# A change to a kernel

A Trainium2 kernel in raw Bass. Each change is traced through the code before it is run; then its result is given, and at the end why.

## The inputs

From the reference program:

~~~python
D_MODEL = 2048
BATCH = 1
SEQ = 256
DEPTH = 2
HEAD_DIM = 64
DIFF_HEADS = 8
DIFF_QK = 2 * DIFF_HEADS * HEAD_DIM
DIFF_V_DIM = 2 * HEAD_DIM
DIFF_V = DIFF_HEADS * DIFF_V_DIM
Q_BLOCK = 128
SWA_Q_HEADS = 16
SWA_KV_HEADS = 2
SWA_GROUP = SWA_Q_HEADS // SWA_KV_HEADS
SWA_WINDOW = 128
SWA_BLOCK = 128
SWA_Q = SWA_Q_HEADS * HEAD_DIM
SWA_KV = SWA_KV_HEADS * HEAD_DIM
EVEN_SPLITS = [DIFF_QK, DIFF_QK, DIFF_V, SWA_Q, SWA_KV, SWA_KV]
EVEN_IN = sum(EVEN_SPLITS)
MIX_WIDTH = DIFF_V + SWA_Q
LRU_WIDTH = D_MODEL
LRU_BLOCKS = 8
LRU_BLOCK_DIM = LRU_WIDTH // LRU_BLOCKS
CONV_WIDTH = 4
LRU_C = 8.0
D_FF = 4 * D_MODEL
N_EVEN = (DEPTH + 1) // 2
N_ODD = DEPTH // 2
EPS = 1e-6
DEPTH_2 = 1
ATTN_WIDTH = D_MODEL // 2
SSM_WIDTH = D_MODEL - ATTN_WIDTH
HEAD_DIM_2 = 128
N_HEADS = ATTN_WIDTH // HEAD_DIM_2
ROT_DIM = HEAD_DIM_2 // 4
ROPE_THETA = 500000.0
DILATED_PATTERNS = ((128, 1), (512, 4), (2048, 16))
ATT_BLOCK = 128
SSM_GROUP = 16
SSM_STATE = 64
DT_MIN = 1e-3
def setup_inputs(seed=0):
    out = dict(first_inputs(seed))
    for name, value in second_inputs(seed + 1).items():
        if name != "x":
            out[name + "_2"] = value
    return out
def setup_inputs(seed=0):
    import zlib
    import numpy as np
    out = dict(_drawn_inputs(seed))
    spreads = {}
    factors = {'even_sinks': 3.428,
     'odd_gate_b': 8.0,
     'norm1_g_2': 8.0,
     'a_re_2': 64.0,
     'a_im_2': 57.04,
     'log_dt_2': 64.0,
     'b_re_2': 64.0,
     'b_im_2': 64.0,
     'c_re_2': 64.0,
     'c_im_2': 64.0,
     'b_glu_2': 28.19,
     'norm2_g_2': 7.657,
     'final_g_2': 7.766}
    for name, (base, spread) in spreads.items():
        noise = np.random.default_rng([zlib.crc32(name.encode()), seed]).standard_normal(out[name].shape)
        drawn = base * np.exp(spread * noise) if base else spread * noise
        out[name] = __import__('jax').numpy.asarray(drawn.astype(out[name].dtype))
    for name, factor in factors.items():
        out[name] = (out[name] * factor).astype(out[name].dtype)
    return out
~~~

## The kernel

This version passes the check below. Parts that the changes do not touch are left out, as marked.

~~~python
from collections import namedtuple
from contextlib import ExitStack, contextmanager
import math
import numpy as np
import concourse.bass as bass
from concourse import mybir
F32 = mybir.dt.float32
F32R = mybir.dt.float32r
ALU = mybir.AluOpType
ACT = mybir.ActivationFunctionType
AX_X = mybir.AxisListType.X
P = 128
SEQ = 256
M = SEQ // P
D = 2048
KT = D // P
CH = 512
KU = 2
UNIT = KU * CH
NCH = D // CH
RAW_SLOTS, RING, AHEAD = 8, 4, 3
# ... lines 22 to 32 left out
STAGES = (("post_mix_g", 0), ("post_mlp_g", 0), ("post_mix_g", 1), ("post_mlp_g", 1))
# ... lines 34 to 36 left out
SEMAPHORES = {
# ... lines 38 to 58 left out
    "half_free_dve": "vector has read a chunk's first token tile out of PSUM",
    "psum_free_act": "scalar has read a chunk out of its PSUM pair",
    "psum_free_dve": "vector has read a chunk out of its PSUM pair",
    "staged": "vector: a chunk is staged for its turn (squared, gelu or rotary applied)",
    "turned": "tensor: a staged chunk, or a part of x, is turned in PSUM",
    "split_hi": "scalar: the hi part of turned features is written",
    "split_done": "vector: their lo part too, the turned PSUM is free",
    "squared": "scalar: sums of squares of a chunk, or of a token tile of it, are written, tmp is free",
    "tot_ready": "vector: the tokens' sums of squares are added up",
    "root_ready": "scalar: root of the mean square + eps",
    "rs_ready": "vector: its reciprocal, the stage's rms factors",
    "gain_loaded": "a chunk of a gain is on all partitions (16 a chunk)",
    "gain_used": "vector: it is multiplied in",
    "x_ready": "vector: a chunk of the residual stream (of a token tile, in a lead with a norm) is up to date",
    "out_ready_dve": "vector: the first half of the features of a token tile is normed",
    "out_ready_act": "scalar: the second half",
    "gelu_a": "scalar: the square, and then the sigmoid, of a gelu",
    "gelu_b": "vector: the sigmoid's argument",
    "lam_dot": "vector: the dot products of lambda's vectors",
    "lam_exp": "scalar: exp of lambda's products, or exp(-|lru lambda|)",
    "a_scores": "tensor: scores of an item of the first layer's attention",
# ... lines 80 to 154 left out
    "d_hi": "scalar: its hi part",
    "d_lo": "vector: its lo part, the bank is free",
    "act_step": "scalar: one instruction's output is there for its next",
    "dve_step": "the same for vector",
    "pool_step": "the same for gpsimd",
}
# ... lines 161 to 166 stand in the diff
        self.n, self.turn, self.stride, self.evacuated_by = {}, None, {}, None
    def add(self, name, k=1):
        self.n[name] = self.n.get(name, 0) + k
        return self.at(name)
    def any(self, name, back=0):
        return self.n.get(name, 0) > back
    def at(self, name, back=0):
        value = self.n.get(name, 0) - back
        return value if self.turn is None or not self.stride.get(name) else self.turn * self.stride[name] + value
    @contextmanager
    def loop(self, turn, trips, **stride):
        before = dict(self.n)
# ... lines 179 to 185 left out
def build(nc, i, out):
# ... lines 187 to 197 left out
    with ExitStack() as ctx:
        base = 18688
        K = 1024
        def at(name, offset, shape, dt=F32):
            return nc.alloc_sbuf_tensor_at(name, [P] + shape, dt, offset=base + int(offset * K))
# ... lines 203 to 205 left out
        xt_h, xt_l = at("xt_h", 64, [KT, SEQ], F32R), at("xt_l", 80, [KT, SEQ], F32R)
        ht_h, ht_l = at("ht_h", 96, [KT, SEQ], F32R), at("ht_l", 112, [KT, SEQ], F32R)
        xres, acc = at("xres", 128, [M, D]), at("acc", 144, [M, D])
# ... lines 209 to 215 stand in the diff
        sink = at("sink", 174.5, [16])
        small = at("small", 174.5625, [N_SMALL])
# ... lines 218 to 245 left out
        pair = [ctx.enter_context(nc.psum_tensor(f"pair{k}", [P, M, CH], F32)) for k in range(2)]
        turn_ps = ctx.enter_context(nc.psum_tensor("turn_ps", [P, 4, SEQ], F32))
        misc_ps = ctx.enter_context(nc.psum_tensor("misc_ps", [P, 2, CH], F32))
# ... lines 249 to 251 left out
        sems = {name: ctx.enter_context(nc.semaphore(name)) for name in SEMAPHORES}
        SS, SSX, TOT, ROOT, RPOST, RS, LAM = 0, 8, 16, 18, 20, 22, 24
        LAMS, MAXN, SUMS, RSUM, ESINK, SUB = 26, 32, 36, 40, 48, 64
        eps_col, nsink, unused = stat[:, 127:128], stat[:, 128:144], stat[:, 144:145]
        def st(a, n=1):
            return stat[:, a:a + n]
# ... lines 258 to 292 left out
        class Program:
# ... lines 294 to 308 left out
            setup = chunk = gates = s5_params = glu = final = mix_at = heads_at = prepare = split_window = nothing
            def turn_slot(self, prev, units):
                return (4 if prev.kind in ("gelu", "rope") else min(3, units - 2)) if prev else -1
            def lead_psum(self, k):
                if k % 3 == 0:
# ... lines 314 to 319 stand in the diff
                self.T.add(self.HALF[self.BY[kind]])
        class Sync(Program):
            def setup(self):
                sp = self.eng
                for dst, src in (
                    (xres[:], x_in),
# ... lines 326 to 339 left out
                ):
                    sp.dma_start(dst, src).then_inc(sems["loaded"], 16)
# ... lines 342 to 353 left out
                ):
                    sp.dma_start(dst, src).then_inc(sems["params_loaded"], 16)
# ... lines 356 to 363 left out
            def chunk(self, kind, w, units=8, width=CH, lead=None, slot=None, prep=None, **_):
                src, t0, col0 = w
                if lead and lead.kind == "post":
                    self.T.add("x_ready", len(TILES))
                cols = slice(col0, col0 + width) if isinstance(col0, int) else bass.ds(col0, width)
# ... lines 369 to 382 left out
                    self.eng.wait_ge(sems["x_ready"], self.T.at("x_ready"))
# ... lines 384 to 426 left out
                    self.eng.wait_ge(sems["x_ready"], self.T.at("x_ready"))
# ... lines 428 to 452 left out
            def final(self):
                for m in range(M):
                    for half, who in enumerate(("out_ready_dve", "out_ready_act")):
                        self.eng.wait_ge(sems[who], self.T.add(who))
                        cols = slice(half * D // 2, (half + 1) * D // 2)
                        self.eng.dma_start(out_v[:, m, cols], acc[:, m, cols]).then_inc(sems["stored"], 16)
                self.eng.wait_ge(sems["stored"], 16 * 2 * M)
        class Scalar(Program):
# ... lines 461 to 471 left out
            def convs(self, n):
                for _ in range(n):
                    self.conv()
            def conv(self):
                T, u = self.T, self.T.n.get("unit", 0)
                if T.turn is None and u == UNITS:
                    return
                slot, r = u % RAW_SLOTS, u % RING
                self.eng.wait_ge(sems[f"raw{slot}"], T.add(f"raw{slot}", 16))
                if T.turn is not None or u >= RING:
                    self.eng.wait_ge(sems["unit_used"], T.at("unit", RING - 1))
                nc.scalar.activation(hi[:, r], raw[:, slot], ACT.Copy).then_inc(sems["hi_ready"], 1)
                T.add("unit")
            def evac(self, kind, ps, m, dst=None, width=CH):
                T, by = self.T, self.BY[kind]
                if m == 0:
                    self.half_chunk(kind)
                else:
                    T.add(by)
                if by == "psum_free_act":
                    if m == 0:
                        self.eng.wait_ge(sems["turned"], T.at("turned"))
                        if kind == "gelu":
                            self.eng.wait_ge(sems["staged"], T.at("staged"))
                        self.eng.wait_ge(sems["half_used"], T.at("half_used"))
                    else:
                        self.eng.wait_ge(sems["unit_used"], T.at("pe"))
                    func = {"relu2": ACT.Relu, "silu": ACT.Silu}.get(kind, ACT.Copy)
                    if kind == "kv":
                        for c, to in ((0, stg[:, m, 0:P]), (P, v_swa[:, m])):
                            nc.scalar.activation(to, ps[:, m, c:c + P], ACT.Copy, scale=st(RS + m))
                        for c in range(2):
                            a = nc.scalar.activation(stg[:, m, P + 64 * c:P + 64 * c + 64],
                                                     ps[:, m, 64 - 64 * c:128 - 64 * c], ACT.Copy, scale=st(RS + m))
                    else:
                        to = stg[:, m, 0:width] if dst is None else dst[:, m]
                        a = nc.scalar.activation(to, ps[:, m, 0:width], func, scale=st(RS + m))
                    a.then_inc(sems[by if m else self.HALF[by]], 1)
                if m == 0:
                    return
                if kind == "gelu":
                    self.eng.wait_ge(sems[by], T.at(by))
                    nc.scalar.activation(tmp[:], stg[:], ACT.Square).then_inc(sems["gelu_a"], 1)
                    T.add("gelu_a")
                if kind in ("relu2", "rope"):
                    T.add("staged")
            def gelu_finish(self):
                T = self.T
                self.eng.wait_ge(sems["gelu_b"], T.add("gelu_b"))
                nc.scalar.activation(tmp[:], tmp[:], ACT.Sigmoid).then_inc(sems["gelu_a"], 1)
                T.add("gelu_a")
                T.add("staged")
            def square_sums(self, n, final=False):
                if final:
                    self.eng.wait_ge(sems["x_ready"], self.T.add("x_ready"))
                self.eng.wait_ge(sems["psum_free_dve"], self.T.at("psum_free_dve"))
# ... lines 528 to 534 stand in the diff
            def split(self, to):
                T = self.T
                T.add("turned")
                if to[0] == "conv":
                    self.eng.wait_ge(sems["turned"], T.at("turned"))
                    self.eng.wait_ge(sems["split_done"], T.at("split_done"))
# ... lines 541 to 547 left out
                elif to[0] is not None:
                    self.eng.wait_ge(sems["turned"], T.at("turned"))
                    nc.scalar.activation(to[0], turn_ps[:], ACT.Copy).then_inc(sems["split_hi"], 1)
                    T.add("split_hi")
                T.add("split_done")
            def split_conv(self, to):
                T, done = self.T, "conv_done" if to[0] == "conv" else "lru_z"
                self.eng.wait_ge(sems[done], T.add(done))
                nc.scalar.activation(ht_h[:, to[1]:to[1] + 4], conv_o[:], ACT.Copy).then_inc(sems["split_hi"], 1)
                T.add("split_hi")
            def chunk(self, kind, w, units=8, width=CH, prev=None, lead=None, to=None, dst=None, n=0, ss=True,
                      more=False, final=False, gate=None, lru=None, constant=False, slot=None, slot1=None, prep=None, bank=0,
                      stage=None, tail=False, **_):
                T, ps = self.T, pair[bank]
# ... lines 562 to 569 left out
                else:
                    at = self.turn_slot(prev, units)
                    for j in range(units - AHEAD if tail else units):
# ... lines 573 to 575 left out
                        if prep is not None:
                            self.prepare(prep, j)
                            if tail and j == 4:
                                self.prepare(prep, 6)
                        if slot is not None:
                            self.mix_at(slot + j)
                        if slot1 is not None:
                            self.heads_at(slot1 + j)
# ... lines 584 to 594 stand in the diff
                            self.split_conv(prev.to)
                        if j == 0 and prev and prev.kind == "gelu":
                            self.gelu_finish()
# ... lines 598 to 611 left out
                if kind in self.TURNED:
                    return Pending(kind, ps, to, width)
                if kind in ("add", "set") and (ss or final):
                    if more:
                        self.unsquared = n
# ... lines 617 to 625 stand in the diff
                    self.convs((0, 1, 2, 4)[n])
                if lead.kind in ("first", "plain"):
                    self.root(D)
                    self.eng.wait_ge(sems["rs_ready"], self.T.add("rs_ready"))
            def post_lead(self, lead):
                T = self.T
                T.n["x_base"] = T.n.get("x_ready", 0)
                T.add("x_ready", len(TILES))
                self.out_square(0)
                self.tile_root(0)
# ... lines 636 to 661 stand in the diff
            def out_square(self, m):
# ... lines 663 to 678 stand in the diff
                                     ).then_inc(sems["root_ready"], 1)
                self.T.add("root_ready")
            def tile_hi(self, lead, p, m):
                T, src, tok = self.T, self.lead_psum(TILES.index((p, m))), slice(m * P, (m + 1) * P)
                for h in range(2):
                    self.eng.wait_ge(sems["turned"], T.add("turned"))
                    for k in range(2):
                        t = 4 * p + 2 * h + k
                        c = lead.gain_col + t
                        a = nc.scalar.activation(lead.x_hi[:, t, tok], src[h][:, k], ACT.Copy, scale=col[:, c:c + 1])
                    a.then_inc(sems["split_hi"], 1)
                    T.add("split_hi")
                    T.add("split_done")
            def root(self, width):
                self.eng.wait_ge(sems["tot_ready"], self.T.add("tot_ready"))
                ins = nc.scalar.activation(st(ROOT, M), st(TOT, M), ACT.Sqrt, scale=1.0 / width, bias=eps_col)
                ins.then_inc(sems["root_ready"], 1)
                self.T.add("root_ready")
            def part(self, lead, n):
                kind, c0, _, th, _ = lead
                T = self.T
                self.eng.wait_ge(sems["turned"], T.add("turned"))
                src = self.part_psum(n)
                for half in range(2):
# ... lines 703 to 708 left out
                    a.then_inc(sems["split_hi"], 1)
# ... lines 710 to 713 left out
                if kind in ("first", "plain"):
                    if T.any("squared"):
                        self.eng.wait_ge(sems["squared"], T.at("squared"))
                    for m in range(M):
                        a = nc.scalar.activation(tmp[:, m], xres[:, m, n * CH:(n + 1) * CH], ACT.Square,
                                                 accum_out=st(SSX + 4 * m + n))
                    a.then_inc(sems["squared"], 1)
# ... lines 721 to 734 left out
            def gate(self, c, g):
                T, ps = self.T, (pair[1], misc_ps)[g]
# ... lines 737 to 834 left out
            def prepare(self, g, j):
                if j == 3 and g < 8:
# ... lines 837 to 842 left out
                    for ri in range(2):
                        turned = pair[1][:, 1, ri * P:(ri + 1) * P].rearrange("p (j h q) -> p j h q", h=2, q=16)
                        to = c_out[:, ri].rearrange("p (j h q) -> p j h q", h=2, q=16)
                        for h in range(2):
                            half = slice(64 * h, 64 * h + 64)
                            a = nc.scalar.activation(to[half, :, h], turned[half, :, h], ACT.Copy,
                                                     scale=1.0 - 2.0 * ri)
# ... lines 850 to 952 left out
                self.eng.wait_ge(sems["rs_ready"], self.T.add("rs_ready"))
# ... lines 954 to 956 left out
        class Vector(Program):
# ... lines 958 to 969 left out
            def convs(self, n):
                for _ in range(n):
                    self.conv()
            def conv(self):
                T, u = self.T, self.T.n.get("unit", 0)
                if T.turn is None and u == UNITS:
                    return
                slot, r = u % RAW_SLOTS, u % RING
                self.eng.wait_ge(sems["hi_ready"], T.at("unit", -1))
                nc.vector.tensor_tensor(lo[:, r], raw[:, slot], hi[:, r].bitcast(F32),
                                        ALU.subtract).then_inc(sems["lo_ready"], 1)
                T.add("unit")
            def evac(self, kind, ps, m, dst=None, width=CH, pe=None):
                T, by = self.T, self.BY[kind]
                if m == 0:
                    self.half_chunk(kind)
                else:
                    T.add(by)
                if by == "psum_free_act":
                    if m == 0:
                        return
                    if kind == "relu2":
                        self.eng.wait_ge(sems[by], T.at(by))
                        nc.vector.tensor_tensor(stg[:], stg[:], stg[:], ALU.mult).then_inc(sems["staged"], 1)
                        T.add("staged")
                    elif kind == "gelu":
                        self.eng.wait_ge(sems["gelu_a"], T.add("gelu_a"))
                        ins = nc.vector.tensor_scalar(tmp[:], tmp[:], GELU_3, GELU_1, ALU.mult, ALU.add)
                        ins.then_inc(sems["dve_step"], 1)
                        self.eng.wait_ge(sems["dve_step"], T.add("dve_step"))
                        nc.vector.tensor_tensor(tmp[:], tmp[:], stg[:], ALU.mult).then_inc(sems["gelu_b"], 1)
                        T.add("gelu_b")
                    elif kind == "rope":
                        self.rope()
                    return
                if m == 0:
                    if kind == "up":
                        self.eng.wait_ge(sems["psum_free_act"], T.at("psum_free_act"))
                    self.eng.wait_ge(sems["half_used"], T.at("half_used"))
                else:
                    self.eng.wait_ge(sems["unit_used"], pe or T.at("pe"))
                if kind == "up":
                    a = nc.vector.scalar_tensor_tensor(stg[:, m], ps[:, m], st(RS + m), stg[:, m], ALU.mult, ALU.mult)
                elif kind == "set":
                    a = nc.vector.tensor_copy(dst[:, m], ps[:, m])
                else:
                    a = nc.vector.tensor_tensor(dst[:, m], ps[:, m], dst[:, m], ALU.add)
                a.then_inc(sems[by if m else self.HALF[by]], 1)
# ... lines 1018 to 1020 left out
                nc.vector.tensor_tensor(stg[:], stg[:], tmp[:], ALU.mult).then_inc(sems["staged"], 1)
# ... lines 1022 to 1036 left out
                ins.then_inc(sems["staged"], 1)
# ... lines 1038 to 1044 left out
                    self.eng.wait_ge(sems["turned"], T.at("turned"))
# ... lines 1046 to 1052 left out
                    self.eng.wait_ge(sems["turned"], T.at("turned"))
# ... lines 1054 to 1056 left out
                    self.eng.wait_ge(sems["turned"], T.at("turned"))
                    a = nc.vector.tensor_copy(to[1], turn_ps[:, 0:to[1].shape[1]])
                else:
                    self.eng.wait_ge(sems["split_hi"], T.add("split_hi"))
                    a = nc.vector.tensor_tensor(to[1], turn_ps[:], to[0].bitcast(F32), ALU.subtract)
                a.then_inc(sems["split_done"], 1)
# ... lines 1063 to 1080 left out
                self.eng.wait_ge(sems["split_hi"], T.add("split_hi"))
                nc.vector.tensor_tensor(ht_l[:, t0:t0 + 4], conv_o[:], ht_h[:, t0:t0 + 4].bitcast(F32),
                                        ALU.subtract).then_inc(sems["split_done"], 1)
            def chunk(self, kind, w, units=8, width=CH, prev=None, lead=None, to=None, dst=None, n=0, ss=True,
                      more=False, final=False, gate=None, lru=None, constant=False, slot=None, slot1=None, bank=0,
                      stage=None, tail=False, **_):
                T, ps = self.T, pair[bank]
# ... lines 1088 to 1135 left out
            def lead(self, lead):
# ... lines 1137 to 1141 left out
                self.convs(2)
                self.lo_part(lead, 3)
                self.convs(4)
                if kind in ("first", "plain"):
                    self.eng.wait_ge(sems["squared"], self.T.add("squared", 4))
# ... lines 1147 to 1161 stand in the diff
                self.tile_factor(1)
                self.residual(0, 1)
# ... lines 1164 to 1184 stand in the diff
                nc.vector.tensor_reduce(st(TOT + m), st(SS + 4 * m, 4), AX_X, ALU.add).then_inc(sems["tot_ready"], 1)
                T.add("tot_ready")
            def tile_factor(self, m):
                T = self.T
                self.eng.wait_ge(sems["root_ready"], T.add("root_ready"))
                nc.vector.reciprocal(st(RPOST + m), st(ROOT + m)).then_inc(sems["dve_step"], 1)
                self.eng.wait_ge(sems["dve_step"], T.add("dve_step"))
            def apply_gain(self, n):
# ... lines 1193 to 1206 stand in the diff
                T, src, tok = self.T, self.lead_psum(TILES.index((p, m))), slice(m * P, (m + 1) * P)
                T.add("turned", 2)
                for h in range(2):
                    self.eng.wait_ge(sems["split_hi"], T.add("split_hi"))
                    for k in range(2):
                        t = 4 * p + 2 * h + k
                        c = lead.gain_col + t
                        a = nc.vector.scalar_tensor_tensor(lead.x_lo[:, t, tok], src[h][:, k], col[:, c:c + 1],
                                                           lead.x_hi[:, t, tok].bitcast(F32), ALU.mult, ALU.subtract)
                    a.then_inc(sems["split_done"], 1)
                    T.add("split_done")
            def norm_factor(self, sums, dst, tell=None):
                T = self.T
                nc.vector.tensor_reduce(st(TOT, M), st(sums, 8).rearrange("p (m n) -> p m n", m=M), AX_X,
                                        ALU.add).then_inc(sems["tot_ready"], 1)
                T.add("tot_ready")
                self.eng.wait_ge(sems["root_ready"], T.add("root_ready"))
                ins = nc.vector.reciprocal(st(dst, M), st(ROOT, M))
                if tell:
                    ins.then_inc(sems[tell], 1)
                    T.add(tell)
                else:
                    ins.then_inc(sems["dve_step"], 1)
                    self.eng.wait_ge(sems["dve_step"], T.add("dve_step"))
            def residual(self, p, m):
# ... lines 1232 to 1240 stand in the diff
                T.add("turned")
                for half in range(2):
                    self.eng.wait_ge(sems["split_hi"], T.add("split_hi"))
                    t = 4 * n + 2 * half
                    if c0 is None:
                        a = nc.vector.tensor_tensor(tl[:, t:t + 2], src[:, 2 * half:2 * half + 2],
# ... lines 1247 to 1252 left out
                    a.then_inc(sems["split_done"], 1)
                    T.add("split_done")
            def lru_constant(self):
# ... lines 1256 to 1265 left out
                nc.vector.reciprocal(z[4], z[3]).then_inc(sems["dve_step"], 1)
# ... lines 1267 to 1540 left out
            def glu_product(self, n):
                half = n // 2
# ... lines 1543 to 1554 left out
            def item_bias(self, k):
# ... lines 1556 to 1563 left out
                src = misc_ps[:, b].rearrange("p (s c) -> p s c", s=2)[:, :, 0:keys]
# ... lines 1565 to 1570 left out
            def item_probs(self, k):
# ... lines 1572 to 1581 left out
                nc.vector.tensor_reduce(st(SUMS + q, 2), pb, AX_X, ALU.add).then_inc(sems["dve_step"], 1)
                self.eng.wait_ge(sems["dve_step"], T.add("dve_step"))
                nc.vector.reciprocal(st(r, 2), st(SUMS + q, 2)).then_inc(sems["d_probs"], 1)
# ... lines 1585 to 1592 left out
            def item_lo(self, k):
# ... lines 1594 to 1596 left out
                nc.vector.tensor_tensor(xt_l[:, t:t + 2, tok], turn_ps[:, 2:4, 0:P],
                                        xt_h[:, t:t + 2, tok].bitcast(F32), ALU.subtract).then_inc(sems["d_lo"], 1)
            def gained(self, n):
                T, cols = self.T, slice(n * CH, (n + 1) * CH)
                self.eng.wait_ge(sems["psum_free_dve"], T.at("psum_free_dve"))
                nc.vector.tensor_tensor(xres[:, :, cols], xres[:, :, cols], acc[:, :, cols], ALU.add
                                        ).then_inc(sems["x_ready"], 1)
                self.eng.wait_ge(sems["x_ready"], T.add("x_ready"))
# ... lines 1605 to 1611 stand in the diff
                self.eng.wait_ge(sems["squared"], T.at("squared"))
                self.norm_factor(SSX, RS, "rs_ready")
                self.eng.wait_ge(sems["rs_ready"], T.at("rs_ready"))
                for m in range(M):
                    y = acc[:, m, 0:D // 2]
                    nc.vector.tensor_scalar(y, y, st(RS + m), None, ALU.mult).then_inc(sems["out_ready_dve"], 1)
        class Tensor(Program):
# ... lines 1619 to 1656 left out
            def turn(self, prev):
                self.eng.wait_ge(sems[self.STAGED[prev.kind]], self.T.at(self.STAGED[prev.kind]))
                self.eng.wait_ge(sems["split_done"], self.T.at("split_done"))
# ... lines 1660 to 1664 left out
                a.then_inc(sems["turned"], 1)
                self.T.add("turned")
                self.T.add("split_done")
            def chunk(self, kind, w, x=None, units=8, width=CH, prev=None, lead=None, to=None, n=0, x_tiles=None,
                      slot=None, slot1=None, prep=None, bank=0, ready=None, tail=False, **_):
                T, ps = self.T, pair[bank]
# ... lines 1671 to 1676 left out
                post = lead is not None and lead.kind == "post"
# ... lines 1678 to 1685 left out
                for group in groups:
                    whole = len(group) == 1
                    for m in range(1 if whole else M):
                        if m and 0 in group:
                            self.other_half_free()
                        for j in group:
                            if j == at and m == 0:
                                self.turn(prev)
                            if j == units - end and m == 0 and prev and kind in ("add", "set"):
# ... lines 1695 to 1702 stand in the diff
                                self.turn_tile(0)
                            self.part_wait(ready, j, m)
                            self.unit(x, ps, self.tile(x_tiles, width, j), j == 0, j == units - 1, width,
# ... lines 1706 to 1713 stand in the diff
                                if slot1 is not None:
                                    self.heads_at(slot1 + j)
                        if not whole and m == 0:
                            T.n["unit"] -= len(group)
                    if not whole:
# ... lines 1719 to 1725 left out
                if tail:
                    self.turn_tile(1)
                self.half_chunk(kind)
                self.last_by = self.BY[kind]
                T.add(self.last_by)
                if kind in ("relu2", "gelu", "rope"):
# ... lines 1732 to 1739 stand in the diff
                    T.n["lead_base"], T.n["x_base"] = T.n["split_done"], T.n.get("x_ready", 0)
                self.eng.wait_ge(sems["x_ready"], T.n["x_base"] + k + 1)
                self.eng.wait_ge(sems["split_done"], T.n["lead_base"] + (2 * k - 4 if k >= 3 else 0))
                to = self.lead_psum(k)
                for h in range(2):
                    for e in range(2):
                        c = p * CH + (2 * h + e) * P
                        a = nc.tensor.transpose(to[h][:, e], xres[:, m, c:c + P], ident[:])
                    a.then_inc(sems["turned"], 1)
                T.add("turned", 2)
                T.add("split_done", 2)
                T.add("x_ready")
            def tile(self, x_tiles, width, j):
                return x_tiles[j] if x_tiles else UNIT // width * j
            def lead_wait(self, lead, j):
                if lead:
                    self.eng.wait_ge(sems["split_done"], self.T.n["lead_base"] + 1 + j)
# ... lines 1757 to 1770 left out
            def turn_part(self, lead, n):
# ... lines 1772 to 1774 left out
                if n >= 2:
                    self.eng.wait_ge(sems["split_done"], T.n["lead_base"] + 2 * (n - 1))
                elif n == 0:
                    if T.any("split_done"):
                        self.eng.wait_ge(sems["split_done"], T.at("split_done"))
# ... lines 1780 to 1784 left out
                src = xres
# ... lines 1786 to 1790 left out
                a.then_inc(sems["turned"], 1)
                T.add("turned")
                T.add("split_done", 2)
            def gates(self, c):
                T = self.T
                self.eng.wait_ge(sems["split_done"], T.at("split_done"))
                if c:
                    self.eng.wait_ge(sems["gate_free"], 2 * c)
                for g in range(2):
                    ps, r = (pair[1], misc_ps)[g], T.n["unit"] % RING
# ... lines 1801 to 1826 left out
            def head_scores(self, k):
# ... lines 1828 to 1830 left out
                    self.eng.wait_ge(sems["split_done"], self.T.at("split_done"))
                if k:
                    self.eng.wait_ge(sems["a_biased"], k)
                for s in range(2):
                    half = slice(64 * s, 64 * s + 64)
# ... lines 1836 to 1841 left out
            def head_turn(self, k):
# ... lines 1843 to 1849 left out
                src, heads = (scores, 2) if kind == "window" else (probs, 1)
# ... lines 1851 to 1881 left out
                    self.eng.wait_ge(sems["split_done"], self.T.at("split_done"))
# ... lines 1883 to 1930 left out
                    self.eng.wait_ge(sems["split_done"], self.T.at("split_done"))
# ... lines 1932 to 1964 left out
                    self.eng.wait_ge(sems["split_done"], self.T.at("split_done"))
# ... lines 1966 to 1977 left out
                    self.eng.wait_ge(sems["split_done"], self.T.at("split_done"))
# ... lines 1979 to 2132 left out
                    self.eng.wait_ge(sems["x_ready"], T.add("x_ready", len(TILES)))
# ... lines 2134 to 2194 left out
        def mlp_group(e, w1, w2, g, lead=None, params=False, prep=False, stage=None):
# ... lines 2196 to 2215 left out
        def swiglu_group(e, g, hidden, lead=None, last=False):
# ... lines 2217 to 2243 left out
                e.chunk("add", (w_even_out, 0, n * CH), x=XT, x_tiles=(0, 2, 4, 6), units=4, dst=acc_cols(n), n=n,
                        more=n < NCH - 1, slot1=OUT_DIFF + 4 * n, ready="diff" if n == 0 else None, stage=0,
                        tail=n == NCH - 1)
# ... lines 2247 to 2332 left out
~~~

## The check

Each version is built for the chip and then run in the instruction-level simulator with its race detector on. The run must end, and the outputs must be finite and agree with the reference within bounds. A version can fail by a data race, a semaphore race, a deadlock, NaN or inf, wrong values, a read of memory that it has not written, or a refusal by the build. The simulator fills memory that was never written with NaN and refuses most reads of bytes that still belong to an earlier tile.

## Change 1, to the kernel above

~~~diff
--- before.py
+++ after.py
@@ -161,6 +161,7 @@
 N_LOADS, N_PARAM_LOADS = 15, 9
 Lead = namedtuple("Lead", "kind gain_col parts x_hi x_lo")
 TILES = ((0, 0), (1, 0), (0, 1), (1, 1), (2, 0), (2, 1), (3, 0), (3, 1))
+LATE = {2: 8, 3: 10}
 Pending = namedtuple("Pending", "kind ps to width")
 class Tally:
     def __init__(self):
@@ -209,7 +210,7 @@
         stg, tmp = at("stg", 160, [M, CH]), at("tmp", 164, [M, CH])
         col = at("col", 168, [3 * P])
         ident = at("ident", 169.5, [P])
-        gain = at("gain", 170, [CH])
+        gains = [at("gain", 170, [CH])[:], tmp[:, 1]]
         stat = at("stat", 172, [256])
         lamv = at("lamv", 173, [4, 64])
         subg = at("subg", 174, [1])
@@ -314,6 +315,9 @@
                     return [turn_ps[:, 2 * h].rearrange("p (k s) -> p k s", s=P) for h in range(2)]
                 ps = (pair[1], misc_ps)[k % 3 - 1]
                 return [ps[:, h, 0:SEQ].rearrange("p (k s) -> p k s", s=P) for h in range(2)]
+            def late_psum(self, p):
+                return [ps.rearrange("p (k s) -> p k s", s=SEQ)
+                        for ps in ((pair[1], misc_ps)[p - 2][:, 0], (pair[1], misc_ps)[p - 2][:, 1])]
             HALF = {"psum_free_act": "half_free_act", "psum_free_dve": "half_free_dve"}
             def half_chunk(self, kind):
                 self.T.add("half_used")
@@ -528,7 +532,7 @@
                 self.eng.wait_ge(sems["squared"], self.T.at("squared"))
                 src, sums = (xres, SSX) if final else (acc, SS)
                 for m in range(M):
-                    a = nc.scalar.activation(tmp[:, m], src[:, m, n * CH:(n + 1) * CH], ACT.Square,
+                    a = nc.scalar.activation(stg[:, m], src[:, m, n * CH:(n + 1) * CH], ACT.Square,
                                              accum_out=st(sums + 4 * m + n))
                 a.then_inc(sems["squared"], 1)
                 self.T.add("squared")
@@ -584,11 +588,13 @@
                         if j == (0 if units == 4 else 1) and self.unsquared is not None:
                             self.square_sums(self.unsquared, final)
                             self.unsquared = None
-                        if j == (4 if units == 8 else 0 if tail else 1) and stage is not None:
-                            name, l = STAGES[stage]
-                            self.load_gain(4 * stage + n, i[name][l, n * CH:(n + 1) * CH])
-                        if j == 3 and final:
-                            self.load_gain(16 + n, i["final_g_2"][n * CH:(n + 1) * CH])
+                        if j == (4 if units == 8 else 1) and stage is not None and n < NCH - 1:
+                            for k in ((0, 1) if n == 0 else (n + 1,)):
+                                name, l = STAGES[stage]
+                                self.load_gain(4 * stage + k, i[name][l, k * CH:(k + 1) * CH])
+                        if j == 3 and final and n < NCH - 1:
+                            for k in ((0, 1) if n == 0 else (n + 1,)):
+                                self.load_gain(16 + k, i["final_g_2"][k * CH:(k + 1) * CH])
                         if j == at:
                             self.split(prev.to)
                         if j == at + 2 and prev and prev.to[0] in ("conv", "lru"):
@@ -617,9 +623,11 @@
                     else:
                         self.square_sums(n, final)
             def load_gain(self, q, src):
-                if q:
-                    self.eng.wait_ge(sems["gain_used"], q)
-                nc.scalar.dma_start(gain[:], src.partition_broadcast(P)).then_inc(sems["gain_loaded"], 16)
+                if q >= 2:
+                    self.eng.wait_ge(sems["gain_used"], q - 1)
+                if q % 2:
+                    self.eng.wait_ge(sems["staged"], self.T.at("staged"))
+                nc.scalar.dma_start(gains[q % 2], src.partition_broadcast(P)).then_inc(sems["gain_loaded"], 16)
             def lead(self, lead):
                 for n in range(4):
                     self.part(lead, n)
@@ -636,26 +644,20 @@
                 self.convs(2)
                 self.tile_hi(lead, 0, 0)
                 self.conv()
+                self.out_square(1)
                 self.tile_hi(lead, 1, 0)
-                self.out_square(1)
                 self.tile_root(1)
                 self.conv()
                 self.tile_hi(lead, 0, 1)
                 self.tile_hi(lead, 1, 1)
-                for p, m in TILES[0:4]:
-                    self.x_square(p, m)
+                self.x_square(0, 0)
                 self.conv()
-                self.tile_hi(lead, 2, 0)
-                self.tile_hi(lead, 2, 1)
-                self.conv()
-                self.tile_hi(lead, 3, 0)
-                self.tile_hi(lead, 3, 1)
-                self.conv()
-                self.x_square(2, 0)
-                self.x_square(2, 1)
-                self.conv()
-                self.x_square(3, 0)
-                self.x_square(3, 1)
+                self.x_square(0, 1)
+                self.late_hi(lead, 2)
+                self.convs(3)
+                self.late_hi(lead, 3)
+                self.x_square(1, 0)
+                self.x_square(1, 1)
                 self.convs(2)
                 self.root(D)
                 self.eng.wait_ge(sems["rs_ready"], T.add("rs_ready"))
@@ -663,16 +665,27 @@
                 T, free = self.T, ("half_free_dve", "psum_free_dve")[m]
                 self.eng.wait_ge(sems[free], T.at(free))
                 self.eng.wait_ge(sems["squared"], T.at("squared"))
-                nc.scalar.activation(tmp[:, m], acc[:, m, 3 * CH:4 * CH], ACT.Square, accum_out=st(SS + 4 * m + 3)
+                nc.scalar.activation(stg[:, m], acc[:, m, 3 * CH:4 * CH], ACT.Square, accum_out=st(SS + 4 * m + 3)
                                      ).then_inc(sems["squared"], 1)
                 T.add("squared")
-            def x_square(self, p, m):
-                T = self.T
-                self.eng.wait_ge(sems["x_ready"], T.n["x_base"] + TILES.index((p, m)) + 1)
+            def x_square(self, half, m):
+                T, w = self.T, 2 * CH
+                self.eng.wait_ge(sems["x_ready"], T.n["x_base"] + TILES.index((2 * half + 1, m)) + 1)
                 self.eng.wait_ge(sems["squared"], T.at("squared"))
-                nc.scalar.activation(tmp[:, m], xres[:, m, p * CH:(p + 1) * CH], ACT.Square,
-                                     accum_out=st(SSX + 4 * m + p)).then_inc(sems["squared"], 1)
+                nc.scalar.activation(stg[:].rearrange("p m n -> p (m n)"), xres[:, m, half * w:(half + 1) * w], ACT.Square,
+                                     accum_out=st(SSX + 4 * m + half)).then_inc(sems["squared"], 1)
                 T.add("squared")
+            def late_hi(self, lead, p):
+                T, src = self.T, self.late_psum(p)
+                for h in range(2):
+                    self.eng.wait_ge(sems["turned"], T.add("turned"))
+                    for k in range(2):
+                        t = 4 * p + 2 * h + k
+                        c = lead.gain_col + t
+                        a = nc.scalar.activation(lead.x_hi[:, t], src[h][:, k], ACT.Copy, scale=col[:, c:c + 1])
+                    a.then_inc(sems["split_hi"], 1)
+                    T.add("split_hi")
+                    T.add("split_done")
             def tile_root(self, m):
                 self.eng.wait_ge(sems["tot_ready"], self.T.add("tot_ready"))
                 nc.scalar.activation(st(ROOT + m), st(TOT + m), ACT.Sqrt, scale=1.0 / D, bias=eps_col
@@ -1147,15 +1160,15 @@
                     self.norm_factor(SSX, RS, "rs_ready")
             def post_lead(self, lead):
                 T = self.T
+                self.tile_gain(0)
                 self.sum_squares(0)
-                self.tile_gain(0)
                 self.tile_factor(0)
                 self.residual(0, 0)
                 self.residual(1, 0)
                 self.conv()
                 self.tile_lo(lead, 0, 0)
+                self.evac(*self.unread)
                 self.conv()
-                self.evac(*self.unread)
                 self.tile_lo(lead, 1, 0)
                 self.sum_squares(1)
                 self.conv()
@@ -1164,21 +1177,26 @@
                 self.conv()
                 self.residual(1, 1)
                 self.tile_lo(lead, 0, 1)
+                self.residual(2, 0)
                 self.tile_lo(lead, 1, 1)
-                self.residual(2, 0)
                 self.residual(2, 1)
                 self.conv()
-                self.tile_lo(lead, 2, 0)
-                self.tile_lo(lead, 2, 1)
+                self.late_lo(lead, 2)
                 self.tile_gain(1)
                 self.residual(3, 0)
+                self.residual(3, 1)
+                self.convs(2)
+                self.late_lo(lead, 3)
                 self.conv()
-                self.residual(3, 1)
-                self.tile_lo(lead, 3, 0)
-                self.tile_lo(lead, 3, 1)
-                self.convs(4)
-                self.eng.wait_ge(sems["squared"], T.add("squared", len(TILES)))
-                self.norm_factor(SSX, RS, "rs_ready")
+                self.eng.wait_ge(sems["squared"], T.add("squared", 4))
+                halves = st(SSX, 8).rearrange("p (m n) -> p m n", m=M)[:, :, 0:2]
+                nc.vector.tensor_reduce(st(TOT, M), halves, AX_X, ALU.add).then_inc(sems["tot_ready"], 1)
+                T.add("tot_ready")
+                self.conv()
+                self.eng.wait_ge(sems["root_ready"], T.add("root_ready"))
+                nc.vector.reciprocal(st(RS, M), st(ROOT, M)).then_inc(sems["rs_ready"], 1)
+                T.add("rs_ready")
+                self.conv()
             def sum_squares(self, m):
                 T = self.T
                 self.eng.wait_ge(sems["squared"], T.add("squared"))
@@ -1193,14 +1211,15 @@
                 T, cols = self.T, slice(n * CH, (n + 1) * CH)
                 self.eng.wait_ge(sems["squared"], T.at("squared"))
                 self.eng.wait_ge(sems["gain_loaded"], T.add("gain_loaded", 16))
-                nc.vector.tensor_tensor(acc[:, :, cols], acc[:, :, cols], gain[:].unsqueeze(1).to_broadcast([P, M, CH]),
+                nc.vector.tensor_tensor(acc[:, :, cols], acc[:, :, cols], gains[n % 2].unsqueeze(1).to_broadcast([P, M, CH]),
                                         ALU.mult).then_inc(sems["gain_used"], 1)
                 T.add("gain_used")
             def tile_gain(self, m):
                 T, part = self.T, acc[:, m, 3 * CH:4 * CH]
                 if m == 0:
                     self.eng.wait_ge(sems["gain_loaded"], T.add("gain_loaded", 16))
-                a = nc.vector.tensor_tensor(part, part, gain[:], ALU.mult)
+                    self.eng.wait_ge(sems["half_free_dve"], T.at("half_free_dve"))
+                a = nc.vector.tensor_tensor(part if m else tmp[:, 0], part, gains[1], ALU.mult)
                 a.then_inc(sems["gain_used" if m else "dve_step"], 1)
                 T.add("gain_used" if m else "dve_step")
             def tile_lo(self, lead, p, m):
@@ -1232,9 +1251,22 @@
                 T, cols = self.T, slice(p * CH, (p + 1) * CH)
                 if (p, m) == (3, 1):
                     self.eng.wait_ge(sems["gain_used"], T.at("gain_used"))
-                nc.vector.scalar_tensor_tensor(xres[:, m, cols], acc[:, m, cols], st(RPOST + m), xres[:, m, cols],
+                out = tmp[:, 0] if (p, m) == (3, 0) else acc[:, m, cols]
+                nc.vector.scalar_tensor_tensor(xres[:, m, cols], out, st(RPOST + m), xres[:, m, cols],
                                                ALU.mult, ALU.add).then_inc(sems["x_ready"], 1)
                 T.add("x_ready")
+            def late_lo(self, lead, p):
+                T, src = self.T, self.late_psum(p)
+                T.add("turned", 2)
+                for h in range(2):
+                    self.eng.wait_ge(sems["split_hi"], T.add("split_hi"))
+                    for k in range(2):
+                        t = 4 * p + 2 * h + k
+                        c = lead.gain_col + t
+                        a = nc.vector.scalar_tensor_tensor(lead.x_lo[:, t], src[h][:, k], col[:, c:c + 1],
+                                                           lead.x_hi[:, t].bitcast(F32), ALU.mult, ALU.subtract)
+                    a.then_inc(sems["split_done"], 1)
+                    T.add("split_done")
             def lo_part(self, lead, n):
                 _, c0, _, th, tl = lead
                 T, src = self.T, Scalar.part_psum(self, n)
@@ -1605,7 +1637,7 @@
                 T.add("squared")
                 self.eng.wait_ge(sems["gain_loaded"], T.add("gain_loaded", 16))
                 nc.vector.tensor_tensor(acc[:, :, cols], xres[:, :, cols],
-                                        gain[:].unsqueeze(1).to_broadcast([P, M, CH]), ALU.mult
+                                        gains[n % 2].unsqueeze(1).to_broadcast([P, M, CH]), ALU.mult
                                         ).then_inc(sems["gain_used"], 1)
             def final(self):
                 T = self.T
@@ -1695,8 +1727,10 @@
                                 self.eng.wait_ge(sems["split_done"], T.at("split_done"))
                             if post:
                                 self.tile_wait(lead, j, 1 if whole else m)
-                                if (m, j) in ((0, 3), (1, 0), (1, 2), (1, 3)):
-                                    self.turn_tile(2 + ((0, 3), (1, 0), (1, 2), (1, 3)).index((m, j)))
+                                if (m, j) in ((0, 3), (1, 0)):
+                                    self.turn_tile(2 + m)
+                                if (m, j) == (1, 3):
+                                    self.turn_late(2)
                             elif m == 0:
                                 self.lead_wait(lead, j)
                             if tail and (m, j) == (1, units - 1):
@@ -1706,8 +1740,8 @@
                                       (0, 1) if whole else (m,))
                             if whole or tail and m == 0:
                                 self.prepare(prep, j)
-                            if post and whole:
-                                self.turn_tile(2 + j)
+                            if post and j == 4:
+                                self.turn_late(3)
                             if whole:
                                 if slot is not None:
                                     self.mix_at(slot + j)
@@ -1732,8 +1766,21 @@
                     T.add("staged")
                 return Pending(kind, ps, to, width) if kind in self.TURNED else None
             def tile_wait(self, lead, j, m):
-                k = TILES.index((j // 2, m))
-                self.eng.wait_ge(sems["split_done"], self.T.n["lead_base"] + 2 * k + j % 2 + 1)
+                before = 2 * TILES.index((j // 2, m)) if j < 4 else LATE[j // 2]
+                self.eng.wait_ge(sems["split_done"], self.T.n["lead_base"] + before + j % 2 + 1)
+            def turn_late(self, p):
+                T = self.T
+                self.eng.wait_ge(sems["x_ready"], T.add("x_ready", 2))
+                self.eng.wait_ge(sems["split_done"], T.n["lead_base"] + 2 * p)
+                to = self.late_psum(p)
+                for h in range(2):
+                    for e in range(2):
+                        for m in range(M):
+                            c = p * CH + (2 * h + e) * P
+                            a = nc.tensor.transpose(to[h][:, e, m * P:(m + 1) * P], xres[:, m, c:c + P], ident[:])
+                    a.then_inc(sems["turned"], 1)
+                T.add("turned", 2)
+                T.add("split_done", 2)
             def turn_tile(self, k):
                 T, (p, m) = self.T, TILES[k]
                 if k == 0:
~~~

### Trace

1. Hunks in order.
   - `LATE = {2: 8, 3: 10}` is new.
   - `gain` becomes `gains`: the old 2 KiB slot plus `tmp[:, 1]`. No SBUF is added.
   - `late_psum` is new: both banks of `pair[1]` or of `misc_ps`.
   - `square_sums` scratch moves from `tmp` to `stg`.
   - Gain loads run one chunk earlier, 0 and 1 together. `load_gain` waits change to `gain_used >= q - 1`, plus `staged` for odd q.
   - Scalar `post_lead` is reordered; `x_square` is 1024 wide; `late_hi` is new.
   - Vector `post_lead` is reordered and has 4 squares instead of 8; `late_lo` is new; `tile_gain(0)` writes `tmp[:, 0]`; `residual(3,0)` reads it.
   - `apply_gain` and the final gain index `gains[n % 2]`.
   - Tensor: four single turns become `turn_late(2)` and `turn_late(3)`, and `tile_wait` is remapped.

2. Gain slots. Is q parity equal to n parity? q is 4*stage+k or 16+k, so yes. Load q reuses the slot of q-2, whose use makes `gain_used` q-1. Run: q=0 and 1 have no use wait. In chunk 1 q=2 waits for 1, in chunk 2 q=3 waits for 2. Next stage q=4 waits for 3, q=5 for 4. Final q=16..19 wait for 15..18. The old chunk n also waited for exactly gain n-1 at that place, so the earlier load adds no cycle. Removing the tail's `0 if tail` case is safe: chunk 3 loads nothing.

3. Bytes of `tmp[:, 1]`. Could the DMA land on a live gelu or rope value? Their last read of `tmp` on vector is the instruction into `stg` with `.then_inc(sems["staged"], 1)`, and the load waits `T.at("staged")`. For gelu, scalar counts `staged` in `gelu_finish` at j=0, while the stage loads come at j=4 or 1 and the final ones at j=3. Squares of a `first` lead also write `tmp`, but scalar then waits `rs_ready`, which vector sets after waiting on `squared`. A later gelu square into `tmp` follows scalar's `rs_ready`, after every residual. Heads and preparation code is left out, so their use of `tmp` cannot be seen.

4. `stg` as scratch. Is a staged chunk still waiting for its turn? `prev` is turned inside add chunk 0, before its last unit. The evacuation waits for those units, and `square_sums` waits `psum_free_dve`, so the PE reads are over. Consecutive squares wait for `squared`. The next evacuation into `stg` comes after `self.root(D)`, whose `tot_ready` follows vector's wait for all squares. Ordered.

5. `tile_gain(0)` now precedes `sum_squares(0)`. The old order protected `acc` against `out_square(0)`. The new output is `tmp[:, 0]`, so `acc` is only read by both. The input is covered by `half_free_dve`. Its completion is covered when `tile_factor` waits for the next `dve_step` value, before `residual(3,0)` reads it. `tile_gain(1)` still overwrites `acc`, but after `sum_squares(1)`, so the read by `out_square(1)` is complete.

6. Square counts. Scalar makes 2 `out_square` and 4 `x_square`; vector takes 1+1+4. Thresholds above `x_base`: (0,0) gives 2, (0,1) gives 4, (1,0) gives 7, (1,1) gives 8. Residual order is 00,10,01,11,20,21,30,31, so each 1024-wide span is complete. The sums land in SSX+0,1 and SSX+4,5; `[:, :, 0:2]` of the stride-4 view reads exactly these. Output and input are both [128,1024]. The old `norm_factor` steps are reproduced: `tot_ready`, `root_ready`, `rs_ready` each once.

7. `split_done` counts. Four tiles give 8, late p=2 makes 9 and 10, late p=3 makes 11 and 12. `tile_wait`: j=4 waits 9, j=5 waits 10, j=6 waits 11, j=7 waits 12. `late_hi` covers t=4p+2h+k, so j=2p+h matches. Tensor adds 8+4; scalar and vector also reach 12. `turned` is 2 a call everywhere. `x_ready` on tensor: 4 turns, then +2 and +2, giving 6 and 8.

8. PSUM reuse. Tile 1 used `pair[1]`, tile 2 `misc_ps`, tiles 0 and 3 `turn_ps`. `turn_late(2)` waits for 4 splits, so tile 1 is read. `turn_late(3)` waits for 6, so tile 2 is read. Each h is one whole 2 KiB bank of 2x256 fp32. Scalar reads bank h after its `turned`, vector after its `split_hi`, while the others are in the other bank. The Trainium skill's PSUM page raises a collision only for the same bank and quadrant at once, and that is excluded here. Transposes do not accumulate, so their flags do not matter.

9. Call sites. The `groups` line is left out. The old `turn_tile(2 + j)` when whole had to yield 6 and 7 and never 8, which puts j=4 and 5 alone and 6,7 together. Then `post and j == 4` fires once, and (0,3), (1,0), (1,3) fire once each.

10. Conv counts in the lead: scalar old 2+1+1+1+1+1+1+2 = 10, new 2+1+1+1+3+2 = 10. Vector old 1+1+1+1+1+1+4 = 10, new 1+1+1+1+1+2+1+1+1 = 10.

11. Does the new order deadlock? Scalar's `out_square(1)` needs the second-half evacuation, which vector now runs after `tile_lo(0,0)`; that needs `tile_hi(0,0)`, already before it. The evacuation needs the tail's last unit, behind `turn_tile(0)`, which needs only residual(0,0). `tile_root(1)` needs `sum_squares(1)`, after `tile_lo(1,0)`, whose hi part is earlier on scalar. Conv 5 needs unit 0 used in pass m=1. That unit waits for split 5 (`tile_lo(0,1)`) and `turn_tile(3)` (residual(1,1)), both before vector's conv 5.

12. Later part. Late turn 2 needs residual(2,1), before vector's conv 5. Unit 4 needs conv 5 and split 9. Late turn 3 follows it and needs residual(3,1), placed before vector convs 6 and 7. Scalar convs 6 to 8 need units 1 to 3 used, all ahead of unit 4. Units 6 and 7 need late p=3 and convs 7 and 8, where vector's conv 8 needs nothing from those units. Convs 9 and 10 need units 4 and 5. No cycle remains.

13. Final stage. `gained(n)` uses `gains[n % 2]` with loads 16..19, matching step 2. Operands stay fp32; `tmp[:, 1]` is a [128,512] view like `gain[:]`. Whether an unseen line still names `gain` cannot be told.

14. Weighing. No fault follows from the printed lines. The riskiest new access is the DMA into `tmp[:, 1]`, closed by `self.eng.wait_ge(sems["staged"], self.T.at("staged"))`; next is the reuse of `pair[1]` and `misc_ps`, closed by `T.n["lead_base"] + 2 * p`. The remaining doubt is hidden users of `tmp` and `stg`. The forecast is a pass.

Verdict before the run: it passes the check (chance of passing: 82 in 100).

### Result

The version failed with a semaphore race.

~~~text
SemaphoreRace: DVE (I-8520) waits for semaphore $132 gain_loaded >= 16, which can be met by Activation (I-3700) (incremented it to 16) and also by Activation (I-3702) (incremented it to 32): on hardware the wait may pass after either.
~~~

## Trying a fix

DVE's first gain wait, `gain_loaded >= 16`, is meant for gain 0. In chunk 0 `for k in ((0, 1) if n == 0 else (n + 1,))` makes Activation issue gains 0 and 1 with no wait for gain 0's use between them; I-3700 takes $132 to 16 and I-3702 to 32. Neither DMA is ordered behind the other or behind the DVE wait, and increments may mix, so 16 does not name a landed slot. Waits for gains 1, 2 and later share the slip, as one load always runs ahead. A repair needs one count per slot: load q then follows the use of q-2, hence that slot's previous wait. A wait between the loads on Activation would also order them, but would stall on DMA. All three consumers need the slot's semaphore.

~~~diff
--- before.py
+++ after.py
@@ -68,5 +68,6 @@
     "root_ready": "scalar: root of the mean square + eps",
     "rs_ready": "vector: its reciprocal, the stage's rms factors",
-    "gain_loaded": "a chunk of a gain is on all partitions (16 a chunk)",
+    "gain_loaded": "an even chunk of a gain is on all partitions (16 a chunk)",
+    "odd_gain_loaded": "the same for an odd chunk",
     "gain_used": "vector: it is multiplied in",
     "x_ready": "vector: a chunk of the residual stream (of a token tile, in a lead with a norm) is up to date",
@@ -163,4 +164,5 @@
 TILES = ((0, 0), (1, 0), (0, 1), (1, 1), (2, 0), (2, 1), (3, 0), (3, 1))
 LATE = {2: 8, 3: 10}
+GAIN_LOADED = ("gain_loaded", "odd_gain_loaded")
 Pending = namedtuple("Pending", "kind ps to width")
 class Tally:
@@ -628,5 +630,5 @@
                 if q % 2:
                     self.eng.wait_ge(sems["staged"], self.T.at("staged"))
-                nc.scalar.dma_start(gains[q % 2], src.partition_broadcast(P)).then_inc(sems["gain_loaded"], 16)
+                nc.scalar.dma_start(gains[q % 2], src.partition_broadcast(P)).then_inc(sems[GAIN_LOADED[q % 2]], 16)
             def lead(self, lead):
                 for n in range(4):
@@ -1211,5 +1213,5 @@
                 T, cols = self.T, slice(n * CH, (n + 1) * CH)
                 self.eng.wait_ge(sems["squared"], T.at("squared"))
-                self.eng.wait_ge(sems["gain_loaded"], T.add("gain_loaded", 16))
+                self.eng.wait_ge(sems[GAIN_LOADED[n % 2]], T.add(GAIN_LOADED[n % 2], 16))
                 nc.vector.tensor_tensor(acc[:, :, cols], acc[:, :, cols], gains[n % 2].unsqueeze(1).to_broadcast([P, M, CH]),
                                         ALU.mult).then_inc(sems["gain_used"], 1)
@@ -1218,5 +1220,5 @@
                 T, part = self.T, acc[:, m, 3 * CH:4 * CH]
                 if m == 0:
-                    self.eng.wait_ge(sems["gain_loaded"], T.add("gain_loaded", 16))
+                    self.eng.wait_ge(sems["odd_gain_loaded"], T.add("odd_gain_loaded", 16))
                     self.eng.wait_ge(sems["half_free_dve"], T.at("half_free_dve"))
                 a = nc.vector.tensor_tensor(part if m else tmp[:, 0], part, gains[1], ALU.mult)
@@ -1636,5 +1638,5 @@
                 self.eng.wait_ge(sems["x_ready"], T.add("x_ready"))
                 T.add("squared")
-                self.eng.wait_ge(sems["gain_loaded"], T.add("gain_loaded", 16))
+                self.eng.wait_ge(sems[GAIN_LOADED[n % 2]], T.add(GAIN_LOADED[n % 2], 16))
                 nc.vector.tensor_tensor(acc[:, :, cols], xres[:, :, cols],
                                         gains[n % 2].unsqueeze(1).to_broadcast([P, M, CH]), ALU.mult
~~~

Each slot now counts alone. Load q waits for `gain_used >= q - 1`, which follows the wait and use of q-2, so its 16 increments cannot meet that earlier wait. Each stage and the final norm use two even and two odd chunks, so both counts rise by 32. One semaphore is added; the total is likely within the 256 on the core, of which some are reserved. The remaining risk is a hidden user of `tmp` or `stg`, or an ordering fault in the reordered lead, which this early stop could have masked. Chance of passing: 77 in 100.

The patched version passed the check.

The run confirms the separate counts: the race is gone, no second fault showed, and the added semaphore fits. It was not run on a chip. The patch cures the fault and keeps the early loads; it gives up one semaphore. "Waits for gains 1, 2 and later share the slip, as one load always runs ahead" goes too far: no load follows gain 19's, and load 4 comes after the `rs_ready` that follows gain 3's wait.

## Why change 1 failed

The rule is in the Trainium skill's DMA page: the engines of a DMA finish independently, so two DMAs in flight that share one semaphore can together reach a count before the first has landed. The page records stale reads on trn2 from this. A chip could therefore multiply by a partly loaded gain; this kernel's failing version was not run on one.

Before the change, load q waited for `gain_used >= q`. Gain q-1 had then been waited for and used, so one load at a time was in flight.

The trace in hindsight. Step 2 stopped short. It checked slot parity and the thresholds of `gain_used`, and concluded that "the earlier load adds no cycle". That settles slot reuse and deadlock, but not what a count of `gain_loaded` proves. Step 1 had noted "0 and 1 together", yet no step set `.then_inc(sems["gain_loaded"], 16)` beside `T.add("gain_loaded", 16)`. Step 13 carried the same omission to the final gains, where load 17 waits for `gain_used` 16 and for `staged`, and neither wait holds it until load 16 has landed. Step 14's "No fault follows from the printed lines" is therefore false, because the loop, the waits and the shared semaphore are all printed.

Step 8's "Transposes do not accumulate, so their flags do not matter" lacks support. The PSUM page says that of transposes of 1- or 2-byte elements, and these are fp32. The patched version keeps these transposes, so this was not the fault.

To carry over. When a change moves a DMA load earlier or issues two together, count how many DMAs can be in flight on each completion semaphore. If two share one, a wait for the first one's 16 does not prove that its bytes have landed, even where the buffers are separate.
